# A change to a kernel

A Trainium2 kernel in raw Bass. Each change is traced through the code before it is run; then its result is given, and at the end why.

## The inputs

From the reference program:

~~~python
D_MODEL = 1024
BATCH = 1
SEQ = 256
DEPTH = 2
GRID_W = 64
CTX_LEN = 256
D_SSM = 512
SSM_GROUP = 16
N_SSM_GROUPS = D_SSM // SSM_GROUP
SSM_STATE = 64
D_CONV = 512
CONV_WIDTH = 31
CONV_PAD = CONV_WIDTH // 2
D_MIX = D_SSM + D_CONV
D_IN = D_SSM + 2 * D_CONV
D_FF = 2816
N_EXPERTS = 8
TOP_K = 2
D_FF_EXPERT = 2816
N_MOD = 6
EPS = 1e-6
DT_MIN = 1e-3
DT_MAX = 1e-1
kernel_name = "hybrid_s5_conformer_moe_dit"
~~~

The reference program's inputs, by name, type and shape:

~~~text
x: float32 [1, 256, 1024]
c: float32 [1, 1024]
ctx: float32 [1, 256, 1024]
c_ctx: float32 [1024]
w_ada: float32 [2, 1024, 6144]
b_ada: float32 [2, 6144]
g_pre_mix: float32 [2, 1024]
g_post_mix: float32 [2, 1024]
g_pre_ffn: float32 [2, 1024]
g_post_ffn: float32 [2, 1024]
w_in: float32 [2, 1024, 1536]
ssm_lam_re: float32 [2, 2, 32, 64]
ssm_lam_im: float32 [2, 2, 32, 64]
ssm_log_dt: float32 [2, 2, 32]
ssm_b_re: float32 [2, 2, 32, 64, 16]
ssm_b_im: float32 [2, 2, 32, 64, 16]
ssm_c_re: float32 [2, 2, 32, 16, 64]
ssm_c_im: float32 [2, 2, 32, 16, 64]
ssm_d: float32 [2, 512]
ssm_w_glu: float32 [2, 512, 512]
ssm_b_glu: float32 [2, 512]
conv_w: float32 [2, 31, 512]
conv_b: float32 [2, 512]
conv_ln_g: float32 [2, 512]
conv_ln_b: float32 [2, 512]
w_out: float32 [2, 1024, 1024]
ffn_w_gate: float32 [1, 1024, 2816]
ffn_w_up: float32 [1, 1024, 2816]
ffn_w_down: float32 [1, 2816, 1024]
moe_w_router: float32 [1, 1024, 8]
moe_b_router: float32 [1, 8]
moe_w_gate: float32 [1, 8, 1024, 2816]
moe_w_up: float32 [1, 8, 1024, 2816]
moe_w_down: float32 [1, 8, 2816, 1024]
~~~

## The kernel

This version passes the check below. Parts that the changes do not touch are left out, as marked.

~~~python
from contextlib import ExitStack
import concourse.bass as bass
from concourse import mybir
ALU = mybir.AluOpType
ACT = mybir.ActivationFunctionType
AX_X = mybir.AxisListType.X
F32 = mybir.dt.float32
I32 = mybir.dt.int32
U32 = mybir.dt.uint32
P = 128
HP = 64
TWO_PI = 6.283185307179586
# ... lines 13 to 18 left out
def hybrid_backbone(nc, x, c, ctx_in, c_ctx, w_ada, b_ada, g_pre_mix, g_post_mix, g_pre_ffn, g_post_ffn, w_in,
# ... lines 20 to 22 left out
    _, S, D = x.shape
    T = 2 * S
    L = w_ada.shape[0]
    KC = D // P
    DS = ssm_d.shape[1]
    MC = DS // P
    G, NS, GH = b_re.shape[2:]
    Q = G // 2
    HQ = Q // 2
    CL = P // GH
    NJ = T // CL
    NB = 8
    CW = conv_w.shape[1]
# ... lines 36 to 39 left out
    NE = router_w.shape[2]
    FE = moe_gate.shape[3]
    EPS = 1e-6
    LAT = slice(S, T)
    ALL = slice(0, T)
    assert (S, D, L, DS, G, NS, GH, FN) == (256, 1024, 2, 512, 32, 64, 16, 22) and FE == FF
    with ExitStack() as stack:
        sems = {}
        def sem(name):
            if name not in sems:
                sems[name] = stack.enter_context(nc.semaphore(name))
            return sems[name]
        def sb(name, shape, dt=F32):
            return stack.enter_context(nc.sbuf_tensor(name, shape, dt))
        hT = sb("hT", [P, KC, T])
# ... lines 55 to 60 left out
        ps = stack.enter_context(nc.psum_tensor("ps", [P, 8, 512], F32))
        def view(start, dims, names):
            size = 1
            for d in dims:
                size *= d
            return work[:, start:start + size].rearrange(f"p ({names}) -> p {names}", **dict(zip(names.split(), dims)))
# ... lines 67 to 92 left out
        hid = view(4608, [FN, T], "f t")
        NH = NE // 2
# ... lines 95 to 101 stand in the diff
        hs = view(5376, [2, D], "b f")
# ... lines 103 to 118 stand in the diff
        before = sb("before", [P, P])
        eyeh = sb("eyeh", [P, GH])
# ... lines 121 to 128 left out
        iota_s = aw[:].rearrange("p r l d q b -> p (r l d q b)")[:, 0:NSLOTS]
# ... lines 130 to 140 left out
        norms = sb("norms", [P, 4 * T])
        sq = norms[:, 0:2 * T].rearrange("p (b t) -> p b t", b=2)
# ... lines 143 to 149 stand in the diff
        dg = sb("dg", [P, 4, P])
        wr = sb("wr", [P, KC, NE])
# ... lines 152 to 162 left out
        rank = sb("rank", [P, NE])
        cap = sb("cap", [P, NE])
        slot0 = sb("slot0", [P, NE])
        rel = sb("rel", [P, 2, NE])
# ... lines 167 to 173 left out
        far = sb("far", [P, 2])
        most = sb("most", [P, 1])
# ... lines 176 to 208 left out
        def cols(w, a, b, at=0):
            return at, w.shape[0] // P, b - a, w[:, a:b].rearrange("(k p) n -> p k n", p=P)
        FU = FN // 2
        FH = KC // 2
# ... lines 213 to 227 left out
        steps, used, at = [], [], {}
# ... lines 229 to 283 left out
        def streams(cs):
            return [(1, LAT)] if cs == LAT else [(0, slice(0, S)), (1, LAT)]
        flat_pad = apad[:].rearrange("p m i t -> p (m i t)")[:, 0:2 * D]
# ... lines 287 to 296 stand in the diff
        END = (5, 6, 0, 1)
        assert LAST >= NW
        def big(i):
# ... lines 300 to 305 stand in the diff
            return 2 if big(i) else 1
        def piece(i, j):
# ... lines 308 to 320 stand in the diff
                return [(slice(0, P), 0, 0, 768)]
            return [(slice(0, P), 0, 0, w // 2), (slice(0, TP * (w // 256)), 512, w // 2, 256)]
        NBUF = 12
        gate_end, down_end, up_end, turned = [], [], [], []
        n_blocks = n_parts = 0
        for i in range(NI):
# ... lines 327 to 331 left out
            n_blocks += KC // 2
            up_end.append(n_blocks)
            n_parts += parts(i)
# ... lines 335 to 342 stand in the diff
                b = aT[:].rearrange("p k t -> p (k t)")[:, 2048 * (n - 8):2048 * (n - 8) + 2048]
            else:
                b = norms[:] if n == 10 else Sg.rearrange("p i r s -> p (i r s)")
            return b.rearrange("p (k n) -> p k n", k=2)
        def result(q):
# ... lines 348 to 354 stand in the diff
        def tables_k(queue, l, h, qq):
            n = 4 * l + 2 * h + qq
# ... lines 357 to 370 left out
        def _(sp):
            def load(n):
                if n >= 3:
                    name, count = used[n - 3]
                    sp.wait_ge(sem(name), count)
                if n in grouped:
                    src = by_group(grouped[n][0:DS], 0)
                    for k in range(MC):
                        sp.dma_start(weights(n)[:, k, :], src[k // 2, k % 2]).then_inc(sem(f"ring_in{n % 3}"), 16)
                    if grouped[n].shape[0] > DS:
                        sp.dma_start(weights(n)[:, MC:KC, :], grouped[n][DS:].rearrange("(k p) n -> p k n", p=P))\
                            .then_inc(sem(f"ring_in{n % 3}"), 16)
                    return
                for i, (_, _, _, src) in enumerate(steps[n]):
                    sp.dma_start(weights(n, i), src).then_inc(sem(f"ring_in{n % 3}"), 16)
# ... lines 386 to 397 left out
            sp.dma_start(rows_v[96 + KC:96 + 2 * KC], c[0].rearrange("(c p) -> c p", p=P)).then_inc(r, 16)
            for i, src in enumerate((ctx_in, x)):
                sp.dma_start(xin[:, 2 * i:2 * i + 2, :], src[0].rearrange("(i p) n -> p i n", p=P)).then_inc(sem("x_in"), 16)
# ... lines 401 to 404 left out
            sp.wait_ge(sem("rows_in"), 16 * 13)
            sp.wait_ge(sem("more_rows_in"), 16 * 4)
            for n in range(len(steps)):
# ... lines 408 to 415 left out
                if n == at["down"] + 2:
                    sp.wait_ge(sem("ffn_p"), 14 * FU)
# ... lines 418 to 431 stand in the diff
                    if r not in expert:
                        expert[r] = sp.value_load(by_rank[0:1, r:r + 1], min_val=0, max_val=NE - 1)
                    one = bass.ds(expert[r], 1)
# ... lines 435 to 442 left out
                load_down(n, NI - 1, load, expert)
            def load_down(n, i, load, expert):
# ... lines 445 to 451 stand in the diff
            sp.wait_ge(sem("ranked"), 1)
            experts(0, who_i)
            sp.wait_ge(sem("routed"), 2)
# ... lines 455 to 457 left out
            for q in range(4):
                tt, g = divmod(q, 2)
                sp.wait_ge(sem("rows_out"), q + 1)
                sp.dma_start(out[0, tt * P:(tt + 1) * P, 512 * g:512 * g + 512], result(q)).then_inc(sem("out_done"), 16)
            sp.wait_ge(sem("out_done"), 64)
        @block.gpsimd
        def _(pool):
# ... lines 465 to 470 left out
            pool.memset(ident[:], 0.0).then_inc(n, 1)
# ... lines 472 to 475 left out
            def load_c(l):
                for i, w in enumerate((c_re, c_im)):
                    for q in range(HQ):
                        src = w[l].rearrange("d (f q a) h p -> q a h (d f) p", f=2, a=2)[q]
# ... lines 480 to 502 left out
        def _(act):
# ... lines 504 to 622 left out
            for l in range(L):
# ... lines 624 to 748 left out
                if l == 0:
                    for b in range(2 * FU):
# ... lines 751 to 755 left out
                        if b % 2 == 0:
                            for i, n in enumerate((4, 7)):
                                act.wait_ge(sem("ffn_c"), 7 * b + n)
                                act.activation(sg[:, i, :], sg[:, i, :], ACT.Silu).then_inc(sem("ffn_silu"), 1)
# ... lines 760 to 771 left out
            act.activation(arow.rearrange("p (b n) -> p b n", b=2), ps[:, 6:8, :], ACT.Copy).then_inc(sem("arow_copied"), 1)
            def experts(ph):
                b0, t0, i0, p0 = ph * n_blocks, ph * n_parts, ph * NI, ph * NH
                for k in range(KC):
                    act.wait_ge(sem("gathered"), KC * ph + k + 1)
                    b = 2 * (k % 4)
# ... lines 778 to 789 stand in the diff
                        if i >= 2:
                            act.wait_ge(sem("block_used"), b0 + down_end[i - 2])
                        nt, _, rows, t = piece(i, j)
                        act.activation(hTs[:, i % 2, t:t + nt, 0:rows],
                                       ps[:, 4, 0:P * nt].rearrange("p (t s) -> p t s", t=nt)[:, :, 0:rows],
                                       ACT.Copy).then_inc(sem("h_copied"), 1)
                def copy_y(p):
# ... lines 797 to 808 stand in the diff
                            .then_inc(sem(f"y_ready{g}"), 1)
                def copy_alone():
                    act.wait_ge(sem("block_used"), b0 + down_end[ALONE - 1])
# ... lines 812 to 820 stand in the diff
                        copy_turned(i - 1)
                    act.wait_ge(sem("block_used"), b0 + gate_end[i])
                    for rows, at_, to, n in hidden(i):
# ... lines 824 to 828 left out
                    if i == ALONE:
# ... lines 830 to 838 stand in the diff
            with act.If(over > 0):
                experts(1)
                act.wait_ge(sem("spread"), 2 * SPREADS)
            for tt in range(2):
                a, b = 2 * tt, 2 * tt + 1
                act.wait_ge(sem("spread"), 4 * NH + b + 1)
                act.activation(hs[:, tt, 512:D], ps[:, END[b], :], ACT.Square,
                               scale=D ** -0.5, accum_out=ssq[:, b:b + 1]).then_inc(sem("squared"), 1)
                act.wait_ge(sem("squared"), 3 * tt + 1)
                act.activation(ssq_e[:, tt:tt + 1], ssq[:, b:b + 1], ACT.Identity, bias=eps_t[:, 0:1]).then_inc(sem("squared"), 1)
                act.wait_ge(sem("y_scaled7"), a + 1)
                act.activation(hs[:, tt, 0:512], ps[:, END[a], :], ACT.Square,
                               scale=D ** -0.5, accum_out=ssq[:, a:a + 1]).then_inc(sem("squared"), 1)
                act.wait_ge(sem("squared"), 3 * tt + 3)
                act.activation(rms[:, tt:tt + 1], ssq[:, a:a + 1], ACT.Sqrt, bias=ssq_e[:, tt:tt + 1]).then_inc(sem("rms_ready"), 1)
        @block.tensor
        def _(pe):
            def mm(o, lhs, rhs, start=True, stop=True):
                return pe.matmul(o, lhs, rhs, start=start, stop=stop)
            def turn(o, i, n=P):
                return pe.transpose(o, i, ident[0:n, 0:n])
# ... lines 860 to 1236 left out
            def experts(ph):
                b0, t0, i0, p0 = ph * n_blocks, ph * n_parts, ph * NI, ph * NH
                n = b0
                if ph:
                    pe.wait_ge(sem("spread_added"), SPREADS)
                for k in range(KC):
                    if k >= 4:
                        pe.wait_ge(sem("moved"), MOVED * ph + k - 3)
# ... lines 1245 to 1248 left out
                    for lo, hi in ((0, 512), (512, NSLOTS)):
                        for tt in range(2):
                            if k == 0 and lo == 0:
                                pe.wait_ge(sem("selected"), 2 * ph + tt + 1)
                            last = mm(ps[:, b + lo // 512, 0:hi - lo], ftok[:, tt, P * k:P * k + P], Sel[:, tt, lo:hi], tt == 0, tt == 1)
                    last.then_inc(sem("gathered"), 1)
                def turn_gates():
                    pe.wait_ge(sem("gates_ready"), 2 * (ph + 1))
                    for i in range(4):
# ... lines 1258 to 1268 stand in the diff
                        pe.wait_ge(sem("h_copied"), t0 + turned[i] - parts(i) + j)
                    if i >= 6:
# ... lines 1271 to 1277 stand in the diff
                    def last_slots(n, d):
                        lhs = [xg[:, 2 * d + j, SLOT0[r] + HP:SLOT0[r + 1]] for j in range(2)]
                        for j in range(2):
                            for g in range(w // 256):
                                last = mm(ps[TP * g:TP * g + TP, bank + 1, 0:256], lhs[j],
# ... lines 1283 to 1289 stand in the diff
                        for j in range(2):
                            k = 2 * d + j
                            if heavy(i):
                                lhs = xg[:, k, P * r:P * r + P]
                                mm(ps[:, bank, :], lhs, b[:, j, 0:512], k == 0, k == KC - 1)
                                last = mm(ps[:, bank + 1, 0:w - 512], lhs, b[:, j, 512:w], k == 0, k == KC - 1)
                            elif big(i):
                                for g in range(2):
                                    for t in range(2):
# ... lines 1299 to 1304 stand in the diff
                                    last = mm(ps[HP * g:HP * g + HP, bank, 0:w // 2], lhs,
                                              b[:, j, w // 2 * g:w // 2 * g + w // 2], k == 0, k == KC - 1)
                        if heavy(i) or not big(i):
                            last.then_inc(sem("block_used"), 1)
# ... lines 1309 to 1313 left out
                def project_out(n, i):
                    (r, c), w = items[i], width(i)
                    pe.wait_ge(sem("h_copied"), t0 + turned[i])
                    if c == 0 and p0 + i // 6:
                        for g in range(2):
                            pe.wait_ge(sem(f"y_ready{g}"), 2 * (p0 + i // 6))
                    tiles, blocks = w // P, w // 256
                    def last_slots(n, d):
                        for t in (2 * d, 2 * d + 1):
                            for g in range(4):
                                last = mm(ps[TP * g:TP * g + TP, 6, 0:256], hTs[:, i % 2, 4 + t % 2, TP * (t // 2):TP * (t // 2) + TP],
# ... lines 1325 to 1336 stand in the diff
                                elif big(i):
                                    for e in range(0, HP, TP):
# ... lines 1339 to 1345 stand in the diff
                            last.then_inc(sem("block_used"), 1)
                        else:
# ... lines 1348 to 1350 left out
                def spread(p, q):
                    tt, g = q // 2, q % 2
                    if q < 2:
                        pe.wait_ge(sem(f"y_ready{q}"), 2 * (p0 + p + 1))
# ... lines 1355 to 1390 stand in the diff
                    def turn_last(d):
# ... lines 1392 to 1404 left out
                    if i == 1:
                        pe.wait_ge(sem("moved"), MOVED * (ph + 1))
# ... lines 1407 to 1412 left out
                        pe.wait_ge(sem("h_ready"), i0 + i)
# ... lines 1414 to 1421 stand in the diff
            with pe.If(over > 0):
# ... lines 1423 to 1425 left out
        def _(dve):
            count = [0]
            def link(ins):
                count[0] += 1
                ins.then_inc(sem("dve_chain"), 1)
                dve.wait_ge(sem("dve_chain"), count[0])
# ... lines 1432 to 1437 left out
            tt_, ts_, stt = dve.tensor_tensor, dve.tensor_scalar, dve.scalar_tensor_tensor
# ... lines 1439 to 1443 left out
            swapped, halves = [v.rearrange("x (m a c) -> x m a c", a=2, c=HP) for v in (rows_x, rows_w)]
# ... lines 1445 to 1765 left out
            for l in range(L):
# ... lines 1767 to 1877 left out
                if l == 0:
# ... lines 1879 to 1908 left out
                    for b in range(2 * FU):
# ... lines 1910 to 1916 left out
                        first, second = (hid[:, i, :], hid[:, FU + i, :]) if j else (sg[:, 0, :], sg[:, 1, :])
# ... lines 1918 to 1926 left out
                        if j:
                            dve.wait_ge(sem("ffn_silu"), 2 * i + 1)
                            tt_(first, first, sg[:, 0, :], ALU.mult).then_inc(sem("hid_ready"), 1)
                        combine(b, c22, p5, sum1, after=5)
                        combine(b, c21, product(4), sum1, product_of=4)
                        if j:
                            dve.wait_ge(sem("ffn_silu"), 2 * i + 2)
                            dve.wait_ge(sem("ffn_c"), 7 * b + 7)
                            tt_(second, second, sg[:, 1, :], ALU.mult).then_inc(sem("hid_ready"), 1)
# ... lines 1936 to 1941 left out
                            out_table(1, 0)
# ... lines 1943 to 1949 stand in the diff
            for i in range(2):
# ... lines 1951 to 1963 left out
            tt_(gw[:, :, 0:1], top[:, :, 1:2], top[:, :, 0:1], ALU.subtract).then_inc(sem("top2"), 1)
# ... lines 1965 to 1967 left out
            both = lambda v: v.rearrange("p (i e) -> p i e", i=1).broadcast_to([P, 2, NE])
# ... lines 1969 to 1971 left out
            place = ps[:, 5, 0:2 * NE].rearrange("p (i e) -> p i e", i=2)
            link(stt(key[:], totals, float(NE), iota_s[:, 0:NE], ALU.mult, ALU.subtract))
            link(tt_(above[:], across(key[:]), along(key[:]), ALU.is_gt))
            link(dve.tensor_reduce(rank[:], above[:], AX_X, ALU.add))
            link(tt_(above[:], across(rank[:]), along(iota_s[:, 0:NE]), ALU.is_equal))
            link(tt_(above[:], above[:], across(iota_s[:, 0:NE]), ALU.mult))
# ... lines 1978 to 1991 stand in the diff
                    link(tt_(slot_of[:], rel[:], both(slot0[:]), ALU.add))
                    link(tt_(slot_of[:], slot_of[:], late[:], ALU.add))
                    link(ts_(late[:], rel[:], float(HP + TP), float(SLOT0[NH] - SLOT0[2]), ALU.is_ge, ALU.mult))
# ... lines 1995 to 2003 left out
                for i in range(2):
                    link(ts_(pick, iota_s, mine[:, i, 0:1], None, ALU.is_equal))
# ... lines 2006 to 2034 stand in the diff
            link(dve.reciprocal(gw[:, :, 3:4], gw[:, :, 2:3]))
            link(tt_(gw[:, :, 2:3], gw[:, :, 1:2], gw[:, :, 3:4], ALU.mult))
# ... lines 2037 to 2043 stand in the diff
            def experts(ph):
                b0, i0, p0 = ph * n_blocks, ph * NI, ph * NH
                def copy_y(p):
# ... lines 2047 to 2061 stand in the diff
                for i in range(NI):
                    ended = NH - 1 if i == ALONE else i // 6 - 1 if i % 6 == 0 else -1
# ... lines 2064 to 2069 left out
                    dve.wait_ge(sem("block_used"), b0 + up_end[i])
                    for rows, at_, to, n in hidden(i):
                        o = hs[rows, i % 2, to:to + n]
                        last = tt_(o, o, ps[rows, 2:4, :].rearrange("p b n -> p (b n)")[:, at_:at_ + n], ALU.mult)
                    last.then_inc(sem("h_ready"), 1)
# ... lines 2075 to 2081 stand in the diff
            dve.wait_ge(sem("routed"), 1)
            over = dve.value_load(most_i[0:1, 0:1], min_val=0, max_val=S)
            experts(0)
            with dve.If(over > 0):
                for q in range(4):
                    dve.wait_ge(sem("spread"), 4 * NH + q + 1)
                    dve.tensor_copy(result(q), end_sum(q)).then_inc(sem("spread_added"), 1)
                dve.wait_ge(sem("spread_added"), SPREADS)
                select(1)
                gates(1)
                experts(1)
                dve.wait_ge(sem("spread"), 2 * SPREADS)
            def gained(q):
                dve.wait_ge(sem("spread"), 4 * NH + q + 1)
                if q % 2:
                    dve.wait_ge(sem("squared"), 3 * (q // 2) + 1)
                tt_(quarter_of(last_u[:, q, :]), end_sum(q), quarter_of(arow[:, 512 * (q % 2):512 * (q % 2) + 512]), ALU.mult)\
                    .then_inc(sem("y_scaled7"), 1)
            def root(tt):
                dve.wait_ge(sem("rms_ready"), tt + 1)
                dve.reciprocal(rrms[:, tt:tt + 1], rms[:, tt:tt + 1]).then_inc(sem("rrms_ready"), 1)
            def finish(q):
                tt, g = divmod(q, 2)
                dve.wait_ge(sem("y_scaled7"), q + 1)
                dve.wait_ge(sem("rrms_ready"), tt + 1)
# ... lines 2107 to 2122 left out
def kernel(**inputs):
# ... lines 2124 to 2129 left out
    for name in _INS:
        a = _np.ascontiguousarray(inputs[name])
        arrays[f"in_{name}_dram"] = a
        args.append(nc.dram_tensor(f"in_{name}_dram", a.shape, _mybir.dt.from_np(a.dtype), kind="ExternalInput").ap())
    for i, (shape, dtype) in enumerate(_OUTS):
        dt = _mybir.dt.from_np(_np.dtype(dtype))
        args.append(nc.dram_tensor(f"out_{i}_dram", shape, dt, kind="ExternalOutput").ap())
# ... lines 2137 to 2140 left out
~~~

## The check

Each version is built for the chip and then run in the instruction-level simulator with its race detector on. The run must end, and the outputs must be finite and agree with the reference within bounds. A version can fail by a data race, a semaphore race, a deadlock, NaN or inf, wrong values, a read of memory that it has not written, or a refusal by the build. The simulator fills memory that was never written with NaN and refuses most reads of bytes that still belong to an earlier tile.

## Change 1, to the kernel above

~~~diff
--- before.py
+++ after.py
@@ -95,7 +95,8 @@
         NW = 1
         NM_ = NH - NW
         TP = P // 4
-        SLOTS = [P] * NW + [HP + TP] * NM_ + [HP] * NH
+        TINY = NE - 1
+        SLOTS = [P] * NW + [HP + TP] * NM_ + [HP] * NM_ + [TP]
         SLOT0 = [sum(SLOTS[0:r_]) for r_ in range(NE + 1)]
         NSLOTS = SLOT0[NE]
         xg = view(0, [KC, NSLOTS], "k s")
@@ -103,16 +104,16 @@
         hTs = view(7424, [2, 8, P], "b t s")
         last_u = view(7424, [4, 512], "q n")
         yH = view(9472, [D], "n")
-        yL = view(10496, [512], "n")
-        Gt = view(11008, [NE + NM_, S], "r t")
+        yX = view(10496, [D], "n")
+        yT = view(5120, [256], "n")
+        Gt = view(11520, [NE, S], "r t")
+        GtT = view(13568, [S], "t")
         htok = view(13824, [2, D], "i n")
         arow = view(15872, [D], "n")
         Sg = view(16896, [2, NE, P], "i r s")
         Sel = view(5632, [2, NSLOTS], "i s")
         pick = view(7040, [NSLOTS], "s")
         Sg1 = view(8448, [NE, P], "r s")
-        SgB = view(9728, [2, NM_, P], "i r s")
-        SgB1 = view(10496, [NM_, P], "r s")
         dgA = view(11776, [KC, P], "k s")
         ident = sb("ident", [P, P])
         ones = sb("ones", [P, P])
@@ -143,7 +144,7 @@
         std = norms[:, 2 * T:3 * T]
         rstd = norms[:, 3 * T:4 * T]
         sg = sb("sg", [P, 2, T])
-        yB = sg[:, 0, :]
+        yD = sg[:].rearrange("p b t -> p (b t)")
         gcar = std[:, 0:256].rearrange("p (b d r q) -> p b d r q", d=2, r=2, q=HQ)
         gpre = std[:, 256:512].rearrange("p (d r q b) -> p d r q b", d=2, r=2, q=HQ)
         tS = sg[:, 0, :].rearrange("p (i d r x) -> p i d r x", i=2, d=2, r=2)
@@ -287,10 +288,10 @@
         ftok = flat_pad.rearrange("p (i n) -> p i n", i=2)
         CHUNK = [(0, 1024), (1024, 1024), (2048, 768)]
         NC = len(CHUNK)
-        PAIRS = [1, 0, *range(2, NH)]
-        LAST = PAIRS[-1]
-        items = [(r, c) for p in PAIRS[:-1] for c in range(NC) for r in (p, NH + p)]
-        items += [(r, c) for r in (LAST, NH + LAST) for c in range(NC)]
+        PAIRS = [(1, 4), (0, 6), (2, 5), (3, TINY)]
+        LAST = PAIRS[-1][0]
+        items = [(r, c) for pair in PAIRS[:-1] for c in range(NC) for r in pair]
+        items += [(r, c) for r in PAIRS[-1] for c in range(NC)]
         NI = len(items)
         ALONE = NI - NC
         SPREADS = 4 * NH + 4
@@ -300,6 +301,8 @@
             return items[i][0] < NH
         def heavy(i):
             return items[i][0] < NW
+        def tiny(i):
+            return items[i][0] == TINY
         def width(i):
             return CHUNK[items[i][1]][1]
         def parts(i):
@@ -308,13 +311,23 @@
             w = width(i)
             if heavy(i):
                 return min(4, w // P - 4 * j), 512 * j, P, 4 * j
+            if tiny(i):
+                return 2, 0, TP * (w // 256), 0
             if j:
                 return 2, w // 2, TP * (w // 256), 4
             return w // 256, 0, P, 0
+        def row_pairs(i):
+            return width(i) == 1024 or heavy(i) or tiny(i)
+        def turned_cols(i, c0, t):
+            if row_pairs(i):
+                return slice(c0 + 2 * P * (t // 2) + t % 2, c0 + 2 * P * (t // 2) + 2 * P, 2)
+            return slice(c0 + P * t, c0 + P * t + P)
         def hidden(i):
             w = width(i)
             if heavy(i):
                 return [(slice(0, P), 0, 0, w)]
+            if tiny(i):
+                return [(slice(0, TP * (w // 256)), 0, 0, 256)]
             if not big(i):
                 return [(slice(0, P), 0, 0, w // 2)]
             if w == 1024:
@@ -335,8 +348,18 @@
             turned.append(n_parts)
         n_blocks += width(NI - 1) // 256
         down_end.append(n_blocks)
+        EARLY = NBUF - 1
+        LATE_FROM = 2 * EARLY
+        def home(n):
+            m = n % n_blocks
+            return m % EARLY if m < LATE_FROM else (m - EARLY) % NBUF
+        loads_at = [0] * NBUF
+        landed_at = []
+        for n in range(2 * n_blocks):
+            loads_at[home(n)] += 16
+            landed_at.append(loads_at[home(n)])
         def wblock(n):
-            n %= NBUF
+            n = home(n)
             if n < 8:
                 b = ring[:, 2048 * n:2048 * n + 2048]
             elif n < 10:
@@ -348,7 +371,7 @@
             return hT[:, 2 * q:2 * q + 2, 0:S]
         def quarter_of(v):
             return v.rearrange("p (k t) -> p k t", t=S)
-        MOVED = KC + 5
+        MOVED = KC + 4
         W_BANKS = (2, 3, 4, 0)
         R_BANKS = (0, 1, 2, 3)
         ADA_BANK = {(0, 1): 5, (0, 2): 4, (1, 2): 5}
@@ -418,14 +441,17 @@
                     load_b(1)
             def experts(ph, by_rank):
                 n, expert = ph * n_blocks, {}
-                def load(n, i, src):
-                    if n >= NBUF:
-                        sp.wait_ge(sem("block_used"), n - NBUF + 1)
-                    first = n - ph * n_blocks < NBUF
-                    if first and n % NBUF == NBUF - 1:
-                        sp.wait_ge(sem("gates_turned"), 5 * ph + 4)
-                    sp.dma_start(wblock(n)[:, :, 0:src.shape[2]], src.rearrange("e (k p) n -> p (e k) n", p=P))\
-                        .then_inc(sem(f"block_in{n % NBUF}"), 16)
+                def load(n, i, src, paired=False):
+                    m = n - ph * n_blocks
+                    if m == LATE_FROM:
+                        sp.wait_ge(sem("gates_turned"), 4 * ph + 4)
+                    elif m >= EARLY:
+                        sp.wait_ge(sem("block_used"), n + 1 - (EARLY if m < LATE_FROM else NBUF))
+                    elif ph:
+                        sp.wait_ge(sem("block_used"), n_blocks)
+                    order = "e (p k) n -> p (e k) n" if paired else "e (k p) n -> p (e k) n"
+                    sp.dma_start(wblock(n)[:, :, 0:src.shape[2]], src.rearrange(order, p=P))\
+                        .then_inc(sem(f"block_in{home(n)}"), 16)
                 for i in range(NI):
                     r, c = items[i]
                     f0, w = CHUNK[c]
@@ -445,7 +471,7 @@
                 r, c = items[i]
                 f0, w = CHUNK[c]
                 for d in range(w // 256):
-                    load(n, i, moe_down[0, bass.ds(expert[r], 1), f0 + 256 * d:f0 + 256 * d + 256, :])
+                    load(n, i, moe_down[0, bass.ds(expert[r], 1), f0 + 256 * d:f0 + 256 * d + 256, :], row_pairs(i))
                     n += 1
                 return n
             sp.wait_ge(sem("ftok_turned"), 4)
@@ -778,12 +804,12 @@
                     act.activation(xg[:, k, :], ps[:, b:b + 2, :].rearrange("p b n -> p (b n)")[:, 0:NSLOTS], ACT.Copy)\
                         .then_inc(sem("moved"), 1)
                 for i in range(4):
-                    act.wait_ge(sem("gates_turned"), 5 * ph + i + 1)
+                    act.wait_ge(sem("gates_turned"), 4 * ph + i + 1)
                     act.activation(Gt[:, 4 * (i // 2):4 * (i // 2) + 4, P * (i % 2):P * (i % 2) + P],
                                    ps[:, 4 + i, :].rearrange("p (r s) -> p r s", r=4), ACT.Copy).then_inc(sem("moved"), 1)
-                act.wait_ge(sem("gates_turned"), 5 * ph + 5)
-                act.activation(Gt[:, NE:NE + NM_, :].rearrange("p r (t s) -> p t r s", t=2),
-                               ps[:, 4:6, 0:P * NM_].rearrange("p t (r s) -> p t r s", r=NM_), ACT.Copy).then_inc(sem("moved"), 1)
+                act.wait_ge(sem("moved"), MOVED * ph + MOVED)
+                for q in range(4):
+                    act.activation(GtT[TP * q:TP * q + TP], Gt[P - TP:P, NH, :], ACT.Copy)
                 def copy_turned(i):
                     for j in range(parts(i)):
                         act.wait_ge(sem("h_turned"), t0 + turned[i] - parts(i) + j + 1)
@@ -797,12 +823,13 @@
                     act.wait_ge(sem("block_used"), b0 + down_end[6 * p + 5])
                     if p0 + p:
                         act.wait_ge(sem("spread"), SPREADS * ph + 4 * p)
-                    if PAIRS[p] < NW:
+                    r = PAIRS[p][0]
+                    if r < NW:
                         for g in range(2):
                             act.activation(yH[:, 512 * g:512 * g + 512], ps[:, 5 + g, :], ACT.Copy).then_inc(sem(f"y_ready{g}"), 1)
                         return
                     for q in range(2):
-                        act.activation(yB[TP * q:TP * q + TP, 256 * (q % 2):256 * (q % 2) + 256],
+                        act.activation(yX[TP * (r - NW):TP * (r - NW) + TP, 256 * q:256 * q + 256],
                                        ps[TP * q:TP * q + TP, 6, 0:256], ACT.Copy)
                     for g in range(2):
                         act.activation(yH[HP * g:HP * g + HP, 512 * g:512 * g + 512], ps[HP * g:HP * g + HP, 5, :], ACT.Copy)\
@@ -812,9 +839,9 @@
                     act.wait_ge(sem("spread"), SPREADS * ph + 4 * (NH - 1))
                     for g in range(2):
                         for q in (2 * g, 2 * g + 1):
-                            act.activation(yB[TP * q:TP * q + TP, 256 * (q % 2):256 * (q % 2) + 256],
+                            act.activation(yX[TP * (LAST - NW):TP * (LAST - NW) + TP, 256 * q:256 * q + 256],
                                            ps[TP * q:TP * q + TP, 6, 0:256], ACT.Copy)
-                        act.activation(yH[HP * g:HP * g + HP, 512 * g:512 * g + 512], ps[HP * g:HP * g + HP, 5, :], ACT.Copy)\
+                        act.activation(yD[HP * g:HP * g + HP, 512 * g:512 * g + 512], ps[HP * g:HP * g + HP, 5, :], ACT.Copy)\
                             .then_inc(sem(f"y_ready{g}"), 1)
                 for i in range(NI):
                     if i:
@@ -830,9 +857,8 @@
                         copy_alone()
                 copy_turned(NI - 1)
                 act.activation(root_tick[:], eps_t[:], ACT.Sqrt)
-                act.wait_ge(sem("spread"), SPREADS * ph + 4 * NH)
                 act.wait_ge(sem("block_used"), b0 + n_blocks)
-                act.activation(yH[0:HP, 512:D], ps[0:HP, 7, :], ACT.Copy).then_inc(sem("y_ready1"), 1)
+                act.activation(yT[0:HP], ps[0:HP, 7, 0:256], ACT.Copy).then_inc(sem("y_ready0"), 1)
             experts(0)
             act.wait_ge(sem("routed"), 1)
             over = act.value_load(most_i[0:1, 0:1], min_val=0, max_val=S)
@@ -1258,11 +1284,6 @@
                         for j in range(4):
                             last = turn(ps[:, 4 + i, P * j:P * j + P], Sg[:, i % 2, 4 * (i // 2) + j, :])
                         last.then_inc(sem("gates_turned"), 1)
-                    pe.wait_ge(sem("moved"), MOVED * ph + KC + 2)
-                    for i in range(2):
-                        for j in range(NM_):
-                            last = turn(ps[:, 4 + i, P * j:P * j + P], SgB[:, i, j, :])
-                    last.then_inc(sem("gates_turned"), 1)
                 def turn_h(i, j):
                     pe.wait_ge(sem("h_ready"), i0 + i + 1)
                     if t0 + turned[i] - parts(i) + j:
@@ -1271,7 +1292,7 @@
                         pe.wait_ge(sem("spread_added"), SPREADS * ph + (4 * NH if i >= ALONE else 4 * (i // 6)))
                     nt, c0, rows, _ = piece(i, j)
                     for t in range(nt):
-                        last = turn(ps[:, 4, P * t:P * t + rows], hs[0:rows, i % 2, c0 + P * t:c0 + P * t + P], rows)
+                        last = turn(ps[:, 4, P * t:P * t + rows], hs[0:rows, i % 2, turned_cols(i, c0, t)], rows)
                     last.then_inc(sem("h_turned"), 1)
                 def project_in(n, i, bank, between):
                     r, w = items[i][0], width(i)
@@ -1283,7 +1304,7 @@
                                           wblock(n)[:, j, 256 * g:256 * g + 256], d + j == 0, 2 * d + j == KC - 1)
                         last.then_inc(sem("block_used"), 1)
                     for d in range(KC // 2):
-                        pe.wait_ge(sem(f"block_in{n % NBUF}"), 16 * (n // NBUF + 1))
+                        pe.wait_ge(sem(f"block_in{home(n)}"), landed_at[n])
                         if i == 0 and bank == 0:
                             pe.wait_ge(sem("moved"), MOVED * ph + max(5, 2 * d + 2))
                         b = wblock(n)
@@ -1299,6 +1320,11 @@
                                         mm(ps[HP * g + TP * t:HP * g + TP * t + TP, bank, 0:w // 2],
                                            xg[:, k, SLOT0[r] + TP * t:SLOT0[r] + TP * t + TP],
                                            b[:, j, w // 2 * g:w // 2 * g + w // 2], k == 0, k == KC - 1)
+                            elif tiny(i):
+                                lhs = xg[:, k, SLOT0[r]:SLOT0[r + 1]]
+                                for g in range(w // 256):
+                                    last = mm(ps[TP * g:TP * g + TP, bank, 0:256], lhs,
+                                              b[:, j, 256 * g:256 * g + 256], k == 0, k == KC - 1)
                             else:
                                 lhs = xg[:, k, SLOT0[r]:SLOT0[r] + HP]
                                 for g in range(2):
@@ -1325,12 +1351,17 @@
                                           wblock(n)[:, t % 2, 256 * g:256 * g + 256], c == 0 and t == 0, c == NC - 1 and t == tiles - 1)
                         last.then_inc(sem("block_used"), 1)
                     for d in range(blocks):
-                        pe.wait_ge(sem(f"block_in{n % NBUF}"), 16 * (n // NBUF + 1))
+                        pe.wait_ge(sem(f"block_in{home(n)}"), landed_at[n])
                         b = wblock(n)
                         for j in range(2):
                             t = 2 * d + j
                             first, end = c == 0 and t == 0, c == NC - 1 and t == tiles - 1
                             h, u = divmod(t, blocks)
+                            if tiny(i):
+                                for g in range(4):
+                                    last = mm(ps[TP * g:TP * g + TP, 7, 0:256], hTs[:, i % 2, j, TP * d:TP * d + TP],
+                                              b[:, j, 256 * g:256 * g + 256], first, end)
+                                continue
                             for g in range(2):
                                 if heavy(i):
                                     last = mm(ps[:, 5 + g, :], hTs[:, i % 2, t, :], b[:, j, 512 * g:512 * g + 512], first, end)
@@ -1339,7 +1370,7 @@
                                         mm(ps[HP * g + e:HP * g + e + TP, 5, :], hTs[:, i % 2, u, HP * h + e:HP * h + e + TP],
                                            b[:, j, 512 * g:512 * g + 512], first, end)
                                 else:
-                                    at_ = HP * (1 - g if r >= NH + NW else g)
+                                    at_ = HP * (1 - g)
                                     last = mm(ps[at_:at_ + HP, 7, :], hTs[:, i % 2, u, HP * h:HP * h + HP],
                                               b[:, j, 512 * g:512 * g + 512], first, end)
                         if heavy(i) or not big(i):
@@ -1355,36 +1386,35 @@
                     if q:
                         pe.wait_ge(sem("spread_added"), SPREADS * ph + 4 * p + q)
                     o = ps[:, 4, :]
-                    tok, half = slice(P * tt, P * tt + P), slice(HP * g, HP * g + HP)
-                    r = PAIRS[p]
-                    if r < NW:
-                        mm(o, Gt[:, r, tok], yH[:, 512 * g:512 * g + 512], True, False)
-                        mm(o, Gt[half, NH + r, tok], yL[half, :], False, True).then_inc(sem("spread"), 1)
-                        return
-                    mm(o, Gt[:, NH * g + r, tok], yH[:, 512 * g:512 * g + 512], True, False)
-                    mm(o, Gt[half, NE + r - NW, tok], yB[half, :], False, True).then_inc(sem("spread"), 1)
+                    r = PAIRS[p][0]
+                    mm(o, Gt[:, NH * g + r if r >= NW else r, P * tt:P * tt + P], yH[:, 512 * g:512 * g + 512])\
+                        .then_inc(sem("spread"), 1)
                 def spread_alone(q):
                     tt, g = q // 2, q % 2
                     if q < 2:
                         pe.wait_ge(sem(f"y_ready{g}"), 2 * (p0 + NH) - 1)
                     if q:
                         pe.wait_ge(sem("spread_added"), SPREADS * ph + 4 * (NH - 1) + q)
-                    tok, half = slice(P * tt, P * tt + P), slice(HP * g, HP * g + HP)
-                    mm(ps[:, 4, :], Gt[half, NH * g + LAST, tok], yH[half, 512 * g:512 * g + 512], True, False)
-                    mm(ps[:, 4, :], Gt[half, NE + LAST - NW, tok], yB[half, :], False, True).then_inc(sem("spread"), 1)
+                    tok, half = slice(P * tt, P * tt + P), slice(512 * g, 512 * g + 512)
+                    mm(ps[:, 4, :], Gt[:, NH * g + LAST, tok], yD[:, half], True, False)
+                    mm(ps[:, 4, :], Gt[:, NH, tok], yX[:, half], False, True).then_inc(sem("spread"), 1)
                 def carry(q):
                     if q == 0:
                         pe.wait_ge(sem("spread_added"), SPREADS * ph + 4 * NH)
                     if q == 2:
                         pe.wait_ge(sem("silu_done"), i0 + NI)
                     mm(quarter_of(ps[:, END[q], :]), ident[:], result(q), True, False)
-                def spread_end(q):
-                    tt, g = q // 2, q % 2
-                    if q < 2:
+                def spread_end():
+                    for g in range(2):
                         pe.wait_ge(sem(f"y_ready{g}"), 2 * (p0 + NH))
-                    tok, other = slice(P * tt, P * tt + P), slice(HP * (1 - g), HP * (1 - g) + HP)
-                    mm(ps[:, END[q], :], Gt[other, NH * g + LAST, tok], yH[other, 512 * g:512 * g + 512], False, True)\
-                        .then_inc(sem("spread"), 1)
+                    for turn_ in range(2):
+                        for q in range(4):
+                            tt, g = q // 2, q % 2
+                            quarter = 2 * g + (turn_ + tt) % 2
+                            rows, at_ = slice(TP * quarter, TP * quarter + TP), 256 * (quarter % 2)
+                            last = mm(ps[:, END[q], at_:at_ + 256], GtT[rows, P * tt:P * tt + P], yT[rows, :], False, True)
+                            if turn_:
+                                last.then_inc(sem("spread"), 1)
                 for i in range(NI):
                     if i0 + i:
                         pe.wait_ge(sem("silu_done"), i0 + i)
@@ -1414,8 +1444,7 @@
                     n = project_in(n, i, 2, spread_last)
                 turn_h(NI - 1, 0)
                 project_out(n, NI - 1)
-                for q in range(4):
-                    spread_end(q)
+                spread_end()
             experts(0)
             pe.wait_ge(sem("routed"), 1)
             over = pe.value_load(most_i[0:1, 0:1], min_val=0, max_val=S)
@@ -1943,7 +1972,7 @@
                     copy_y(3, lambda k, cs: aT[:, k, cs], tables)
                     add_back(3, lambda k, cs: aT[:, k, cs])
                     dve.wait_ge(sem("h_ready3"), KC)
-            dve.memset(yB, 0.0).then_inc(sem("spread_zeroed"), 1)
+            dve.memset(yX[P - TP:P, :], 0.0).then_inc(sem("spread_zeroed"), 1)
             dve.memset(hT[:, :, 0:S], 0.0).then_inc(sem("spread_zeroed"), 1)
             dve.wait_ge(sem("logits"), 1)
             link(dve.tensor_copy(lg[:], ps[:, 4:6, 0:NE]))
@@ -1978,14 +2007,15 @@
             link(dve.tensor_reduce(who[:], above[:], AX_X, ALU.add))
             dve.tensor_copy(who_i[:], who[:]).then_inc(sem("ranked"), 1)
             dve.wait_ge(sem("ranked"), 1)
-            link(ts_(cap[:], rank[:], float(NH), float(TP), ALU.is_lt, ALU.mult))
-            link(ts_(slot0[:], rank[:], float(NW), float(TP), ALU.is_lt, ALU.mult))
-            link(tt_(cap[:], cap[:], slot0[:], ALU.add))
+            link(ts_(cap[:], rank[:], float(TINY), None, ALU.is_lt))
+            link(stt(cap[:], rank[:], float(NH), cap[:], ALU.is_lt, ALU.add))
+            link(stt(cap[:], rank[:], float(NW), cap[:], ALU.is_lt, ALU.add))
+            link(ts_(cap[:], cap[:], float(TP), float(TP), ALU.mult, ALU.add))
             link(ts_(slot0[:], rank[:], float(NH), float(TP), ALU.min, ALU.mult))
             link(stt(slot0[:], rank[:], float(HP), slot0[:], ALU.mult, ALU.add))
             link(ts_(late[:, 0], rank[:], float(NW), float(TP), ALU.min, ALU.mult))
             link(tt_(slot0[:], slot0[:], late[:, 0], ALU.add))
-            link(stt(rel[:], place, -float(HP), both(cap[:]), ALU.add, ALU.subtract))
+            link(tt_(rel[:], place, both(cap[:]), ALU.subtract))
             def select(ph):
                 if ph:
                     link(ts_(late[:], rel[:], 0.0, UNROUTED, ALU.is_lt, ALU.mult))
@@ -2006,29 +2036,27 @@
                     stt(Sel[:, i, :], iota_s, mine[:, i, 1:2], pick, ALU.is_equal, ALU.add).then_inc(sem("selected"), 1)
                     dve.wait_ge(sem("selected"), 2 * ph + i + 1)
             def gates(ph):
-                light = iota_s[:, SLOT0[NH]:].rearrange("p (r d s) -> p r d s", r=NH, d=1)
+                light = iota_s[:, SLOT0[NH]:SLOT0[TINY]].rearrange("p (r s) -> p r s", r=NM_)
                 mid = iota_s[:, SLOT0[NW]:SLOT0[NH]].rearrange("p (r s) -> p r s", r=NM_)
-                mid_b = mid[:, :, HP:].rearrange("p r (d s) -> p r d s", d=1).broadcast_to([P, NM_, 4, TP])
                 for i in range(2):
-                    for j, o, b in ((0, Sg[:, i], SgB[:, i]), (1, Sg1, SgB1)):
+                    for j, o in ((0, Sg[:, i]), (1, Sg1)):
                         w = gw[:, i, 3 - j:4 - j]
                         halves = o.rearrange("p r (d s) -> p r d s", d=2)
                         for to, slots in ((o[:, 0:NW].rearrange("p r s -> p (r s)"), iota_s[:, 0:SLOT0[NW]]),
-                                          (halves[:, NH:NH + NW], light[:, 0:NW].broadcast_to([P, NW, 2, HP])),
                                           (halves[:, NW:NH, 0], mid[:, :, 0:HP]),
                                           (halves[:, NH + NW:NE, 1], mid[:, :, 0:HP]),
-                                          (halves[:, NW:NH, 1], light[:, NW:NH, 0]),
-                                          (halves[:, NH + NW:NE, 0], light[:, NW:NH, 0]),
-                                          (b.rearrange("p r (d s) -> p r d s", d=4), mid_b)):
+                                          (halves[:, NW:NH, 1], light),
+                                          (halves[:, NH + NW:NE, 0], light),
+                                          (o[:, NH, 0:P - TP].rearrange("p (r s) -> p r s", r=NM_), mid[:, :, HP:]),
+                                          (o[:, NH, P - TP:P], iota_s[:, SLOT0[TINY]:NSLOTS])):
                             ts_(to, slots, mine[:, i, j:j + 1], w, ALU.is_equal, ALU.mult).then_inc(sem("gate_part"), 1)
                     dve.wait_ge(sem("gate_part"), 28 * ph + 14 * i + 14)
-                    tt_(Sg[:, i], Sg[:, i], Sg1, ALU.add)
-                    tt_(SgB[:, i], SgB[:, i], SgB1, ALU.add).then_inc(sem("gates_ready"), 1)
+                    tt_(Sg[:, i], Sg[:, i], Sg1, ALU.add).then_inc(sem("gates_ready"), 1)
                     dve.wait_ge(sem("gates_ready"), 2 * ph + i + 1)
             select(0)
             link(tt_(key[:], totals, cap[:], ALU.subtract))
             link(dve.tensor_reduce(most[:], key[:], AX_X, ALU.max))
-            link(ts_(most[:], most[:], -float(HP), 0.0, ALU.add, ALU.max))
+            link(ts_(most[:], most[:], 0.0, None, ALU.max))
             dve.tensor_copy(most_i[:], most[:]).then_inc(sem("routed"), 1)
             dve.wait_ge(sem("gate_exp"), 1)
             link(ts_(gw[:, :, 2:3], gw[:, :, 1:2], 1.0, None, ALU.add))
@@ -2037,7 +2065,7 @@
             gates(0)
             link(tt_(key[:], key[:], cap[:], ALU.subtract))
             link(dve.tensor_reduce(far[:, 0:1], key[:], AX_X, ALU.max))
-            link(ts_(far[:, 0:1], far[:, 0:1], float(2 * HP), None, ALU.is_gt))
+            link(ts_(far[:, 0:1], far[:, 0:1], 0.0, None, ALU.is_gt))
             link(tt_(far[:, 1:2], who[:, 1:2], who[:, NH:NH + 1], ALU.subtract))
             link(stt(who[:, NH:NH + 1], far[:, 1:2], far[:, 0:1], who[:, NH:NH + 1], ALU.mult, ALU.add))
             dve.tensor_copy(who2_i[:], who[:]).then_inc(sem("routed"), 1)
@@ -2047,15 +2075,13 @@
                     dve.wait_ge(sem("block_used"), b0 + down_end[6 * p + 5])
                     if p0 + p:
                         dve.wait_ge(sem("spread"), SPREADS * ph + 4 * p)
-                    if PAIRS[p] < NW:
-                        for g in range(2):
-                            dve.tensor_copy(yL[HP * g:HP * g + HP, :], ps[HP * g:HP * g + HP, 7, :]).then_inc(sem(f"y_ready{g}"), 1)
-                        return
-                    dve.tensor_copy(yH[HP:P, 0:512], ps[HP:P, 7, :]).then_inc(sem("y_ready0"), 1)
-                    for q in range(2, 4):
-                        dve.tensor_copy(yB[TP * q:TP * q + TP, 256 * (q % 2):256 * (q % 2) + 256],
+                    r = PAIRS[p][0]
+                    to = yH if r >= NW else yD
+                    dve.tensor_copy(to[HP:P, 0:512], ps[HP:P, 7, :]).then_inc(sem("y_ready0"), 1)
+                    for q in range(2, 4) if r >= NW else ():
+                        dve.tensor_copy(yX[TP * (r - NW):TP * (r - NW) + TP, 256 * q:256 * q + 256],
                                         ps[TP * q:TP * q + TP, 6, 0:256])
-                    dve.tensor_copy(yH[0:HP, 512:D], ps[0:HP, 7, :]).then_inc(sem("y_ready1"), 1)
+                    dve.tensor_copy(to[0:HP, 512:D], ps[0:HP, 7, :]).then_inc(sem("y_ready1"), 1)
                 def add(p, q):
                     dve.wait_ge(sem("spread"), SPREADS * ph + 4 * p + q + 1)
                     tt_(result(q), result(q), quarter_of(ps[:, 4, :]), ALU.add).then_inc(sem("spread_added"), 1)
@@ -2075,7 +2101,7 @@
                     if ended >= 0:
                         add(ended, 3)
                 dve.wait_ge(sem("block_used"), b0 + n_blocks)
-                dve.tensor_copy(yH[HP:P, 0:512], ps[HP:P, 7, :]).then_inc(sem("y_ready0"), 1)
+                dve.tensor_copy(yT[HP:P], ps[HP:P, 7, 0:256]).then_inc(sem("y_ready1"), 1)
             def end_sum(q):
                 return quarter_of(ps[:, END[q], :])
             dve.wait_ge(sem("spread_zeroed"), 2)
~~~

### Trace

1. Hunks in order.
   - Slots: the last rank becomes TINY (32 slots). xg and Sel shrink, yX/yT/GtT are added, Gt drops to 8 rows, yL/SgB/SgB1 go, and yD covers all of sg.
   - PAIRS names both ranks. `tiny`, `row_pairs` and `turned_cols` are added, and piece/hidden gain a tiny case.
   - `home(n)`, `landed_at`, MOVED = 12.
   - SP load waits and the paired row order.
   - ACT: Gt copies, GtT, yX/yD/yT.
   - PE: gate turns, tiny projections, spread, spread_alone, spread_end.
   - DVE: memset of yX, cap/rel, gates, most/far, copy_y, last yT copy.

2. Space in `work`. SLOTS = 128 + 3·96 + 3·64 + 32 = 640, so xg is 0..5120, yT 5120..5376, hs 5376..7424, hTs 7424..9472, yH 9472..10496, yX 10496..11520, Gt 11520..13568, GtT 13568..13824, htok from 13824. The regions tile exactly. Sel is 5632..6912, pick 7040..7680, Sg1 8448..9472; none touches yX. yD is [P,1024] over sg.

3. Slot arithmetic. cap: rank 7 gives 0·32+32 = 32, ranks 4 to 6 give 64, ranks 1 to 3 give 96, rank 0 gives 128. slot0: rank 1 is 32+64+32 = 128, rank 4 is 128+256+32 = 416, rank 7 is 128+448+32 = 608. All equal SLOT0. Does dropping the -HP shift rel? The old cap was 64 short of capacity; the new one is whole, so `tt_(rel, place, cap, subtract)` matches. Can TINY overflow twice? The lowest of eight ranks totals at most 512/8 = 64 = 2·32. Rank 4 has at most 102, below 128. The third batch of rank 1 still lands at rank 4, through SLOT0[NH]-SLOT0[2]. far is totals-2·cap > 0, the same condition as before.

4. Gates. Seven targets times two values of j make 14 per i, as `28 * ph + 14 * i + 14` asks. Index 0 is full; indices 1..3 hold mid|light and 5..7 light|mid; index 4 holds three 32-wide extensions in 0:96 and TINY in 96:128. Shapes [P,3,64] and [P,3,32] agree with light and mid[:, :, HP:]. No Sg column stays unwritten. gates_ready rises once per i, and PE waits for 2.

5. gates_turned is now 4 per phase, and every printed wait uses 4·ph. moved is 8 gathers + 4 Gt copies = 12 = MOVED. ACT waits for moved 12 before reading Gt into GtT, so that same-engine read is guarded. GtT copies carry no increment, but ACT's queue is strict FIFO, and the later yT copy increments y_ready0, which spread_end awaits at 8.

6. Ring. home: m=0..10 → 0..10, 11..21 → 0..10, 22 → 11, 23 → 0, 33 → 10, 34 → 11. Load m=11 waits for block 0 used (n+1-11 = 1). Load m=23 waits for 12, meaning block 11, the previous owner of slot 0. Load 33 waits for block 21, and 34 for block 22. Load 22 overwrites Sg only after gates_turned 4. Could that wait hang? The old code stopped at block 11 for the same count, so PE reaches its gate turns with blocks 0..10. Phase 1 starts after `block_used` n_blocks, so no old owner is left. landed_at counts 16 per load of each home across both phases; with one load of a slot in flight, a wait cannot be met by another DMA.

7. Paired rows. For w=1024 light or mid, hs row 64h+s, column c is f = 512h+c. Tile u takes columns 256(u//2)+u%2 with step 2, so t=2d+j holds f = 256d+2p+j. The weight in `(p k)` order gives row 256d+2p+j. These agree. The extension has f = 256g+c, and tiles 4+t%2 with offset 32(t//2) agree too. Heavy 768: tile 5 is j=1, c0=512, t=1, giving 513+2p, against block 2, j=1: 512+2p+1. Mid 768 is unpaired on both sides. The last slice 257:512:2 has 128 elements.

8. Tiny. Input projection writes ps[32g.., bank, 0:256] with f = 256g+c. hidden covers 128 or 96 rows. The turn yields hTs[p, j, 32g+s] = h[s, 256g+2p+j], and output uses `TP * d`, matching block d. Each quadrant starts its own group, and zero regions are per bank × quadrant, so the starts do not clear each other. One block_used increment per block follows, since tiny is not big.

9. Outputs. Light results always sit at HP·(1-g). Pairs (1,4) and (2,5) match Gt indices 1/5 and 2/6. Rank 6 goes to yD[64:128, 0:512] and yD[0:64, 512:]; rank 3 fills the other two quarters in copy_alone, and Gt indices 3 and 7 match both. yX rows 0..95 come from ranks 1..3, all four column quarters. Rows 96..127 meet the TINY gates in Gt[:, 4], so zero is needed: `dve.memset(yX[P - TP:P, :], 0.0)`, with DVE waiting for spread_zeroed 2 before its y_ready increments. Whether an earlier view still uses these bytes at the memset depends on lines left out; DVE reaches it after both layers' work.

10. y_ready counts. Three pairs give 6 on each semaphore, alone makes 7, and the end adds ACT on 0 and DVE on 1, making 8. Could the end increment of DVE stand in for ACT's alone one? It needs block_used n_blocks, which follows PE's own spread_alone. Phase 1 rewrites of yH and yX wait for spread 20; yT is rewritten after PE has passed spread_added 20. Removing ACT's wait on spread 16 is safe, because yT is not yH.

11. PSUM at the end. Do different row tiles hit one bank together? First round: banks 5,6,0,1 with row tiles 0,64,32,96. Second round: the same banks with 32,96,0,64. The first matmul of round two needs row tile 32, held by q2 of round one, and matmuls complete in program order, so q0's write to bank 5 is over. The second needs tile 96, held by q3, after q1. The last two issue behind these. Each 256-column half gets one addition onto the carried value, and spread rises in q order. ACT and DVE read bank 7 in different quadrants. Lhs and rhs share start partitions 0/32/64/96, all legal tile positions.

12. Quadrant-shifting copies (ps[32q..] to yX[32(r-1)..], Gt[96:128] to GtT) are one-input copies over 32 partitions. The two-scalar `ts_` and three-operand `stt` forms are used elsewhere.

13. Weighing: no count, index or lifetime disagreed. The riskiest new access is the staggered row-tile accumulation in spread_end, closed by `quarter = 2 * g + (turn_ + tt) % 2`; next is the yX memset, whose earlier users are partly unseen. The forecast is a pass.

Verdict before the run: it passes the check (chance of passing: 85 in 100).

### Result

The version failed with a data race.

~~~text
PsumBankConflict: PSUM bank conflict (core 0): PE WRITE(ps) and the earlier PE WRITE(ps) both use PSUM bank 5, partitions 0-31, and nothing orders them: the earlier instruction is PE instruction #5574 and engine PE is only synchronized with PE instructions through #5573. PSUM collision: two Tensor Engine matmuls from different row tiles (stationary operands at SBUF partitions 0 and 32, tiling mode 32x128) write the same PSUM bank quadrant (partitions 0-127 and 0-127) without ordering. The PE array runs different row tiles of one tiling mode concurrently; on trn2 this is NRT error 1004 (PSUM_COLLISION) at 4 or more fp32 columns per matmul and silently wrong sums at 1-2 columns.
Prior Instruction I-11654 :  PE Matmult wait:S[y_ready1]>=8 out=[dt.float32@ps_set+2560:[[4096, 128], [1, 256]]] in=[dt.float32@work_set+5120:[[18944, 32], [1, 256]], dt.float32@work_set+13568:[[18944, 32], [1, 128]]] start_tensor_calc=False stop_tensor_calc=True tile_size=(32, 128) tile_position=(0, 0) 
Current Instruction I-11658 :  PE Matmult out=[dt.float32@ps_set+2816:[[4096, 128], [1, 256]]] in=[dt.float32@work_set+611328:[[18944, 32], [1, 256]], dt.float32@work_set+619776:[[18944, 32], [1, 128]]] start_tensor_calc=False stop_tensor_calc=True tile_size=(32, 128) tile_position=(32, 0)  update:S[spread]++1
~~~

## Trying a fix

The message names two PE writes to bank 5. I-11654 is `spread_end`'s q=0, `turn_=0`: quarter 0, SBUF partition 0, columns from `ps_set+2560`. I-11658, four matmuls later, is q=0, `turn_=1`: quarter 1, partition 32, columns from 2816. Both cover all 128 output partitions. Only `y_ready` waits precede the first round, and none stands between the rounds, so PE is synchronized only through #5573. The `quarter` line set it off; step 11 trusted in-order completion, but the PSUM page of the Trainium skill leaves different row tiles writing one bank to software. The other three banks repeat it, with tiles 64/96, 32/0 and 96/64. The repair tried here is a completion wait between the rounds. Counting round one separately leaves every `spread` count unchanged.

~~~diff
--- before.py
+++ after.py
@@ -1409,4 +1409,6 @@
                         pe.wait_ge(sem(f"y_ready{g}"), 2 * (p0 + NH))
                     for turn_ in range(2):
+                        if turn_:
+                            pe.wait_ge(sem("end_half"), 4 * (ph + 1))
                         for q in range(4):
                             tt, g = q // 2, q % 2
@@ -1414,6 +1416,5 @@
                             rows, at_ = slice(TP * quarter, TP * quarter + TP), 256 * (quarter % 2)
                             last = mm(ps[:, END[q], at_:at_ + 256], GtT[rows, P * tt:P * tt + P], yT[rows, :], False, True)
-                            if turn_:
-                                last.then_inc(sem("spread"), 1)
+                            last.then_inc(sem("spread" if turn_ else "end_half"), 1)
                 for i in range(NI):
                     if i0 + i:
~~~

Each phase's first round adds four to `end_half`, and the second starts only at `4 * (ph + 1)`, so all four banks' earlier writes are complete. The wait counts every increment issued so far; the next phase's come after it. Within a round the four banks differ. `spread` still rises four times, in q order. One more semaphore is needed, and the unseen total is probably below the limit. A hidden fault in the final values or the second phase remains the main risk. Chance of passing: 86 in 100.

The patched version stopped with an error in the simulator.

~~~text
RuntimeError: I-11659: start=False matmul into ps outside an open accumulation group in that PSUM bank (none started, already stopped, or the data belongs to another group): missing start=True?
~~~

### A second try, on top of the first

The first fault no longer shows: no collision is reported, and this error, which it hid, is about accumulation groups. I-11659 is likely q=0 of round two, since the four round-one matmuls were I-11654 to I-11657 and the new wait would take one number. `carry` opens each END bank's group with `True, False` over all 512 columns. `spread_end` then passes `False, True` in both rounds, as I-11654's printed `stop_tensor_calc=True` confirms. Round one therefore closes the group although it covers only 256 columns, and round two's `start=False` finds none open in that bank. Splitting the former single closing matmul in two set this off. A start in round two would clear the bank's bits and drop the carried half, so only the stop must move to round two.

~~~diff
--- before.py
+++ after.py
@@ -1415,5 +1415,5 @@
                             quarter = 2 * g + (turn_ + tt) % 2
                             rows, at_ = slice(TP * quarter, TP * quarter + TP), 256 * (quarter % 2)
-                            last = mm(ps[:, END[q], at_:at_ + 256], GtT[rows, P * tt:P * tt + P], yT[rows, :], False, True)
+                            last = mm(ps[:, END[q], at_:at_ + 256], GtT[rows, P * tt:P * tt + P], yT[rows, :], False, turn_ == 1)
                             last.then_inc(sem("spread" if turn_ else "end_half"), 1)
                 for i in range(NI):
~~~

Each END bank now keeps one group: `carry` starts it, round one adds to one half without closing, and round two adds to the other half and stops. Readers wait for `spread`, which only round two raises. The `end_half` wait and all counts stay. The risk is bookkeeping that wants the stopping matmul to cover the first half too, but the refusal after a 256-column stop points to a bank-wide group. Wrong final values remain possible. Chance of passing: 84 in 100.

The patched version passed the check.

The run confirms that the race report and the group error are gone. It does not show whether the `over > 0` phase ran, and the patched version was not run on a chip. The patch cures the fault: the rounds are ordered and the change is kept whole. The wait is wider than the rule asks: it takes all four first-round matmuls, where q=0 of round two needs only its own bank's earlier write.

## Why change 1 failed

The deciding rule is in the PSUM page of the Trainium skill: different row tiles may not write one bank and quadrant at once, and software must order them. Disjoint columns do not help. In the original kernel `other` gave each bank a single 64-row tile and one closing matmul, so neither fault could arise.

The second rule is the simulator's: a `stop` closes the bank's open group on the quadrants that its matmul writes, even when that matmul covers only half of the columns. On silicon that page measured no effect of the stop flag, so this fault concerns the check alone.

A chip is exposed to the first fault: the page measured error 1004 at four or more fp32 columns, and these have 256. Whether the writes overlap at this exact four-matmul spacing, where q=2 of round one uses the same row tile in between, was not run on a chip.

The trace in hindsight. The forecast was wrong at step 11. It listed the two row tiles of each bank, then closed the case for bank 5 with "matmuls complete in program order, so q0's write to bank 5 is over". It took the reuse of row tile 32 as proof that q2, and so q0, had ended. The TensorE page of the Trainium skill says that the next matmul streams while the previous one drains, and that different row tiles run concurrently with starts about 4 ns apart. Completion in order does not show that one write has ended before another starts.

Step 11's own list gives two tiles for each of four banks, and no wait stands between the rounds, which shows the fault before any run. Step 11 also followed the additions without the stop flag: both rounds pass `False, True`, so the group closes a round early. Step 13 repeated the first error by naming the `quarter = ...` line as what closes the risk; that line creates it. The patched version supplies the missing wait and moves the stop to the last round.

To carry over. When a change splits matmuls into smaller row tiles, list the row tile of every write to each PSUM bank and quadrant. Two different row tiles of one tiling mode there, if nothing else already orders them, need a real wait or an explicit drain, because neither in-order completion nor disjoint columns orders them. Then check that only the last matmul of each accumulation group carries the stop.
